# A change to a kernel

A Trainium2 kernel in raw Bass. Each change is traced through the code before it is run; then its result is given, and at the end why.

## The inputs

From the reference program:

~~~python
D_MODEL = 1024
BATCH = 1
SEQ = 512
DEPTH = 2
GRID_W = 64
CTX_LEN = 256
Q_BLOCK = 128
EPS = 1e-6
ROPE_BASE = 10000.0
H_A = 8
Q_LORA = 384
KV_LORA = 256
NOPE_A = 64
ROPE_A = 32
V_A = 64
H_B = 4
DH_B = 64
V_B = 2 * DH_B
D_FF = 2816
CONV_W = 3
QKV_B = H_B * 2 * DH_B
IN_W = Q_LORA + KV_LORA + ROPE_A + 3 * QKV_B + 2 * D_MODEL
N_EVEN = (DEPTH + 1) // 2
N_ODD = DEPTH // 2
POOL_WINDOWS = (2, 4, 8, 16)
POOL_GROUPS = 4
POOL_WIDTH = D_MODEL // 2
POOL_GDIM = POOL_WIDTH // POOL_GROUPS
SGU_GROUPS = 4
SGU_WIDTH = D_MODEL // 2
SGU_GDIM = SGU_WIDTH // SGU_GROUPS
SGU_CHUNK = 128
EVEN_IN = POOL_WIDTH + 2 * SGU_WIDTH
EVEN_MIX = POOL_WIDTH + SGU_WIDTH
NSA_HEADS = 8
NSA_KV_GROUPS = 2
NSA_HPG = NSA_HEADS // NSA_KV_GROUPS
NSA_HEAD_DIM = 64
NSA_WIDTH = NSA_HEADS * NSA_HEAD_DIM
NSA_KV_WIDTH = NSA_KV_GROUPS * NSA_HEAD_DIM
CMP_BLOCK = 32
CMP_STRIDE = 16
CMP_HIDDEN = 128
SEL_BLOCK = 64
SEL_TOPK = 16
WINDOW = 512
FORCE_SCORE = 1.0e4
ROPE_THETA = 500000.0
def setup_inputs(seed=0):
    out = dict(first_inputs(seed))
    for name, value in second_inputs(seed + 1).items():
        if name != "x":
            out[name + "_2"] = value
    return out
def setup_inputs(seed=0):
    import zlib
    import numpy as np
    out = dict(_drawn_inputs(seed))
    spreads = {}
    factors = {'g_mix': 8.0,
     'g_ffn': 3.745,
     'g_q': 8.0,
     'g_kv': 8.0,
     'lam_q1': 7.201,
     'lam_k1': 8.0,
     'lam_q2': 6.692,
     'lam_k2': 7.873,
     'g_sub': 8.0,
     'conv_b': 8.0,
     'ev_sgu_ln_b_2': 6.504,
     'od_cmp_k_pos_2': 8.0}
    for name, (base, spread) in spreads.items():
        noise = np.random.default_rng([zlib.crc32(name.encode()), seed]).standard_normal(out[name].shape)
        drawn = base * np.exp(spread * noise) if base else spread * noise
        out[name] = __import__('jax').numpy.asarray(drawn.astype(out[name].dtype))
    for name, factor in factors.items():
        out[name] = (out[name] * factor).astype(out[name].dtype)
    return out
~~~

## The kernel

This version passes the check below. Parts that the changes do not touch are left out, as marked.

~~~python
import itertools
import math
from contextlib import ExitStack
import numpy as np
from concourse import mybir
P = 128
D = 1024
DC = D // P
N_LAT, N_CTX = 512, 256
N_TOK = N_LAT + N_CTX
CTX, LAT = (0, N_CTX), (N_CTX, N_TOK)
DEPTH = 2
GRID_W = 64
EPS = 1e-6
H_A, NOPE_A, ROPE_A, V_A = 8, 64, 32, 64
# ... lines 16 to 97 left out
    for _ in range(LAYERS[name]):
# ... lines 99 to 133 left out
    def wait_ge(self, signal, *key):
        if signal.known is None:
            return
        self.wait_count(signal.sem, signal.name, signal.known[key] * signal.step)
# ... lines 138 to 143 left out
        self.name, self.views, self.signals = name, views, signals
# ... lines 145 to 159 left out
    def back(self, key, signal, *event):
        self.given[key] = signal.name, event
        return signal(*event)
# ... lines 163 to 172 left out
        self.arena, self.at, self.end = arena, start, end
# ... lines 174 to 213 left out
HEADS = [("A", h) for h in range(H_A)] + [("B", h) for h in range(H_B)]
def pairs_of(streams):
    out = []
    for n, (kind, h) in enumerate(HEADS):
        for s in streams:
            for q0 in range(s[0], s[1], 2 * P):
                keys = N_TOK if s == LAT else N_CTX
                out.append(dict(n=n, kind=kind, h=h, s=s, q0=q0, keys=keys, chunks=keys // (2 * P), i=len(out)))
    return out
# ... lines 223 to 229 left out
def head_items(layer, engine):
    streams = [LAT] if layer == DEPTH - 1 else [LAT, CTX]
    pairs = pairs_of(streams)
# ... lines 233 to 235 left out
    def pieces(n):
        kind, h = HEADS[n]
# ... lines 238 to 253 left out
        steps[-2].append(("prepare",))
        return steps
    plan = [dict(scores=[], pieces=[]) for _ in slots]
    start, at = [], 0
    for p in pairs:
        for a in range(2):
            t = 2 * p["i"] + a
            if p["i"] == 0:
                start.append(("scores", t))
                continue
            at = max(at, first[p["i"]] - 3 + a)
            plan[at]["scores"].append(("scores", t))
    scored = {t: x for x, slot in enumerate(plan) for _, t in slot["scores"]}
    for n in range(1, len(HEADS)):
        steps = pieces(n)
        lo = scored.get(2 * per_head * (n - 1) - 1, -1) + 1 if n > 1 else 0
        hi = scored[2 * per_head * n] - 1
        for i, step in enumerate(steps):
            plan[lo + i * (hi - lo) // len(steps)]["pieces"].append(step)
    gates = [[] for _ in slots]
    second_kind = first[H_A * per_head]
    for x, of_chunk in zip(GATE_AT[len(streams)], EARLY):
        for y, key in zip(x, [(m, s, g) for m, s, g in early_gates(streams) if m == of_chunk]):
            gates[second_kind + y].append(("gate",) + key)
        gates[second_kind + x[-1]].append(("prepare",))
    out = []
    for i, step in enumerate(pieces(0)):
        if i == len(streams):
            out += [("v_a", t) for t in range(N_TOK // P)]
# ... lines 283 to 289 stand in the diff
        out.append(("values", i, c))
        if c == p["chunks"] - 1 and p["kind"] == "B":
            ob.setdefault("ob_square", []).append((x, i))
# ... lines 293 to 297 left out
    for x, (i, c) in enumerate(slots):
        scores = plan[x]["scores"]
        if engine != "act":
            out += scores[0:1]
        out.append(("turn", i, c))
        out += late
        late = []
        of_norm(x, "ob_sum")
        values.append((i, c))
        if len(values) > 2:
            of_values(x, *values.pop(0))
# ... lines 309 to 315 stand in the diff
        for step in plan[x]["pieces"]:
            out += step
            late += [("late",) + y for y in step if y[0] in ("a_q", "a_k")]
        out += scores[1:]
        of_norm(x, "ob_norm")
        of_norm(x, "ob_square")
    out += late
    for x, y in enumerate(values, len(slots)):
        of_values(x, *y)
        of_norm(x, "ob_square")
    for what in ("ob_sum", "ob_root", "ob_norm"):
        of_norm(len(slots) + len(values), what)
    return out
def build(nc, dram, out, book):
    with ExitStack() as ctx:
        n_stat = 6
# ... lines 332 to 347 left out
        arena = ctx.enter_context(nc.sbuf_tensor("arena", [P, arena_n], F32))
# ... lines 349 to 358 left out
        pe, act, dve, pool, sp = (Queue() for _ in range(5))
        banks = buffers("bank", [psum[:, b * BANK:(b + 1) * BANK] for b in range(8)])
# ... lines 361 to 365 left out
        product = signal("product")
        turned = signal("turned")
        copied = signal("copied")
# ... lines 369 to 374 left out
        exped = signal("exped")
# ... lines 376 to 380 left out
        halves_sum = signal("halves_sum")
        w_lo = signal("w_lo")
        scaled = signal("scaled")
# ... lines 384 to 387 left out
        stat = signal("stat")
        weighed = signal("weighed")
# ... lines 390 to 399 left out
        pooled = signal("pool_added")
# ... lines 401 to 418 left out
        ident, ones = common(P), common(P)
        stats = common(n_stat, 6)
# ... lines 421 to 440 left out
        lam_s = lay(DEPTH, 5)
# ... lines 442 to 515 left out
        def mm3(dst, pairs, gates=()):
# ... lines 517 to 539 left out
        def act_square(site, s, c, view, **more):
            row = rows.take(act, site, s, c)[:, 0:view.shape[-1]]
            act.e.activation(row, view, ACT.Square, **more).then_inc(*squared(site, s, c))
# ... lines 543 to 554 left out
        def pool_square_summed(site, s, c, n, w, which):
            if 0 < c < n - 1:
                acc = rstd[:, which, 0:w]
                pool.wait_ge(squared, site, s, c)
                if c > 1:
                    pool.wait_ge(pooled, site, s, c - 1)
                pool.e.tensor_tensor(acc, acc, rows.at(site, s, c)[:, 0:w], ALU.add).then_inc(
                    *rows.back((site, s, c), pooled, site, s, c))
        def pe_square_summed(site, s, n, w, which):
            pe.wait_ge(pooled, site, s, n - 2)
# ... lines 565 to 586 left out
        def mine(l):
            return STREAMS[:1] if l == DEPTH - 1 else STREAMS
        def sp_setup():
            sp.e.dma_start(silu_c, dram["c_pair"].rearrange("(c p) t -> p c t", p=P)).then_inc(*c_in())
            sp.e.dma_start(ident, dram["ident"]).then_inc(*ident_in())
# ... lines 592 to 604 left out
            sp.e.dma_start(lam_q, dram["lam"][:, 0].rearrange("l p a n -> p l a n")).then_inc(*lam_in("q"))
            sp.e.dma_start(lam_k, dram["lam"][:, 1].rearrange("l p a n -> p l a n")).then_inc(*lam_in("k"))
# ... lines 607 to 627 left out
        def act_setup():
# ... lines 629 to 643 left out
            act.wait_ge(dotted, "lam")
            act.e.activation(lam_s[:, :, 2:4], lam_s[:, :, 0:2], ACT.Exp).then_inc(*exped("lam"))
            act_prepare()
        def dve_setup():
# ... lines 648 to 667 left out
            dve.e.tensor_reduce(lam_s[:, :, 0:2], lam_p, AX.X, ALU.add).then_inc(*dotted("lam"))
            dve.wait_ge(exped, "lam")
            for l in range(DEPTH):
                dve.e.scalar_tensor_tensor(
                    out=lam_s[:, l, 4:5], in0=lam_s[:, l, 3:4], scalar=-lam_inits[l], in1=lam_s[:, l, 2:3],
                    op0=ALU.add, op1=ALU.subtract).then_inc(*modded("lam", l))
# ... lines 674 to 677 left out
            dve.wait_ge(copied, "ada", ADA_ON_PE[-1])
# ... lines 679 to 682 left out
        def dve_mods(l, groups, streams):
            for g in groups:
                for s in range(streams):
                    v = mods[l][:, g * DC:(g + 1) * DC, s]
                    a = C1["b_ada"][0] + g * DC
                    dve.e.tensor_tensor(v, v, vec[:, l, a:a + DC], ALU.add).then_inc(*modded("bias", l, g, s))
        def dve_gain(l, which, g, gname, streams):
            a = C1[gname][0]
            for s in range(streams):
                dve.wait_ge(modded, "bias", l, g, s)
                dve.e.scalar_tensor_tensor(
                    out=gain[:, which, :, s], in0=mods[l][:, g * DC:(g + 1) * DC, s], scalar=1.0,
                    in1=vec[:, l, a:a + DC], op0=ALU.add, op1=ALU.mult).then_inc(*modded("gain", l, which, s))
        mod_y = {which: buffers(f"mod_{which}", v) for which, v in
                 ((0, mod_rows), (1, [arena[:, ffn_rows_at + i * T2:ffn_rows_at + (i + 1) * T2] for i in range(2)]))}
        def dve_modulate(l, which, shift_group, site):
            for i, s in enumerate(STREAMS if which == 0 else mine(l)):
# ... lines 700 to 702 left out
                for c in range(DC + 1):
                    if c < DC:
                        y = mod_y[which].take(dve, l, s, c)[:, 0:n]
                        dve.e.scalar_tensor_tensor(
                            out=y, in0=X[:, c, s[0]:s[1]], scalar=gain[:, which, c, i:i + 1], in1=rstd[:, i, 0:n],
                            op0=ALU.mult, op1=ALU.mult).then_inc(*scaled(l, which, s, c))
                    if c:
# ... lines 710 to 712 left out
                        dve.e.scalar_tensor_tensor(
                            out=lo, in0=y, scalar=mod(l, shift_group, c - 1, i), in1=hi.bitcast(F32), op0=ALU.add,
                            op1=ALU.subtract).then_inc(*mod_y[which].back((l, s, c - 1), h_lo, l, which, s, c - 1))
        def act_modulate(l, which, shift_group):
            for i, s in enumerate(STREAMS if which == 0 else mine(l)):
                for c in range(DC):
                    hi, _ = h_part(c, *s)
                    act.wait_ge(scaled, l, which, s, c)
# ... lines 721 to 732 left out
        spare = Layout(arena, wide_at, wide_at + 2 * D)
        PT.append(spare(2, 4 * P, words=split_words))
        ROWS6 = [PR[:, j, :] for j in range(3)] + [row_all[:, 0:N_TOK], rstd_all[:, 0:N_TOK], spare(N_TOK)]
        rot_r = head_lay(P, words=split_words)
        CQF, CKVF = wide_rows(Q_LORA // P, N_TOK), wide_rows(KV_LORA // P, N_TOK)
        KT = wide_rows(N_LAT)
        assert wide_rows.at <= head_lay.at - P
# ... lines 740 to 745 stand in the diff
        VA = Layout(arena, common_end, common_end + DC * N_TOK)(6, H_A, P, words=split_words)
        x_lay = Layout(arena, common_end, common_end + DC * N_TOK)
        OS_B, SQ_B = x_lay(2, N_TOK), x_lay(2, N_TOK)
# ... lines 749 to 753 left out
        def pe_latents(l):
            for name, dst, _, parts, _ in LATENTS:
                n = dst.shape[1]
                squares = []
                for blk, m0, mn in parts:
# ... lines 759 to 766 left out
                    for m in range(mn):
                        for i, s in enumerate(latent_streams(l, name)):
# ... lines 769 to 772 left out
                            if len(squares) >= len(latent_streams(l, name)):
                                pe_square(*squares.pop(0))
# ... lines 775 to 783 left out
        def act_latents(l):
            for name, dst, split, parts, _ in LATENTS:
                n = dst.shape[1]
                for blk, m0, mn in parts:
                    act_prepare()
                    for m in range(m0, m0 + mn):
                        for s in latent_streams(l, name):
# ... lines 791 to 794 left out
                            act.wait_ge(copied, name, l, m, s)
# ... lines 796 to 809 left out
            act.e.activation(KRF[kr, CTX[0]:CTX[1]], banks.at("kr", l, CTX)[kr, 0:N_CTX], ACT.Copy,
                             scale=kc("scale_a")[kr, :]).then_inc(*banks.back(("kr", l, CTX), copied, "kr", l, CTX))
            act.wait_ge(roped, l, "kr")
            act.wait_ge(copied, "kr", l, CTX)
# ... lines 814 to 820 left out
        def dve_latents(l):
# ... lines 822 to 846 left out
            dve.e.tensor_tensor(KRF[kr, lat], KRF[kr, lat], KT[kr, :], ALU.add).then_inc(*roped(l, "kr"))
            for b in range(2):
                for at in (kr, kr2):
                    dve.wait_ge(w_half, "kr", l, b, kr.start)
                    dve.e.scalar_tensor_tensor(out=KH[at, b, 1, :], in0=KRF[kr, :], scalar=1.0 / a_scale,
                                               in1=KH[kr, b, 0, :].bitcast(F32), op0=ALU.mult, op1=ALU.subtract).then_inc(
# ... lines 853 to 859 stand in the diff
            return slice((h % 2) * V_A, (h % 2) * V_A + V_A)
        def tile_of(pairs, t):
# ... lines 862 to 870 left out
        def head_ready(l, n):
            kind, h = HEADS[n]
# ... lines 873 to 876 left out
            if kind == "A":
# ... lines 878 to 893 left out
        def pe_heads(l):
# ... lines 895 to 904 left out
            for item in head_items(l, "pe"):
# ... lines 906 to 952 left out
                elif what == "scores":
# ... lines 954 to 958 left out
                    subs = [slice(0, P)] if p["kind"] == "A" else [slice(0, 64), slice(64, P)]
# ... lines 960 to 970 left out
                    for sub in range(len(subs)):
                        ins[sub].then_inc(*product("scores", l, t, sub))
                elif what == "turn":
# ... lines 974 to 980 stand in the diff
                            kt = 2 * c + x
                            ins = pe.e.transpose(ps[:, j * P:(j + 1) * P], score_rows(2 * i + a)[:, kt * P:(kt + 1) * P],
                                                 ident)
                    ins.then_inc(*turned(l, i, c))
                elif what == "values":
                    i, c = at
                    p = pairs[i]
                    n, h = p["n"], p["h"]
# ... lines 989 to 1001 stand in the diff
                        pe.wait_ge(taken, "v_a", l, 5)
                    else:
                        pe.wait_ge(taken, "v_b", l, h // 2, 5)
                    for x in range(2):
                        hi, lo = (pt[:, s, 256 * x:256 * x + 256] for s in range(2))
                        first, stop, kt = c == 0 and x == 0, last and x == 1, 2 * c + x
                        if p["kind"] == "A":
                            if not first:
                                pe.e.matmul(o[0:V_A, :], VA[:, kt, h, 0:V_A], lo, start=False, stop=False)
                            ins = pe.e.matmul(o, VA[:, kt, h, :], hi, start=first, stop=stop)
                            if first:
                                ins = pe.e.matmul(o[0:V_A, :], VA[:, kt, h, 0:V_A], lo, start=False, stop=False)
# ... lines 1014 to 1017 left out
                    ins.then_inc(*product("values", l, i, c))
# ... lines 1019 to 1032 left out
        def pair_cols(p):
            return slice(p["q0"], p["q0"] + 2 * P)
        def score_bank(p, t, sub):
            return 2 * (t % 2) if p["kind"] == "A" else 2 * sub
        def act_heads(l):
# ... lines 1038 to 1040 left out
            for item in head_items(l, "act"):
# ... lines 1042 to 1044 left out
                elif what == "a_q":
                    n, h, s = at
                    hi = q_half(n, 0)[:, s[0]:s[1]]
                    if s == LAT:
                        act.wait_ge(scaled, "q", l, n)
# ... lines 1050 to 1084 left out
                elif what == "scores":
                    t, = at
                    p, _ = tile_of(pairs, t)
                    st = stats[:, t % n_stat, :]
# ... lines 1089 to 1091 left out
                    for sub in range(1 if p["kind"] == "A" else 2):
                        b = score_bank(p, t, sub) * BANK
                        if sub and t > 1 and pairs[t // 2 - 1]["kind"] == "B":
                            act.wait_ge(weighed, l, t - 2)
                        act.wait_ge(maxed, l, t, sub)
                        row = P2[:, t % 2, :] if sub else score_rows(t)
                        act.e.activation(row[:, 0:p["keys"]], psum[:, b:b + p["keys"]], ACT.Exp, bias=st[:, sub:sub + 1],
                                         accum_out=st[:, 2 + sub:3 + sub]).then_inc(
                            *banks.back(("s0", l, t, sub), exped, l, t, sub))
                        banks.also(("s1", l, t, sub), exped, l, t, sub)
                elif what == "turn":
                    i, c = at
                    n = chunk_no[i, c]
                    if n > 2:
                        act.wait_ge(product, "values", l, *chunks[n - 3])
                    act.wait_ge(turned, l, i, c)
                    act.e.activation(PT[n % 3][:, 0, :], banks.at("turn", l, i, c), ACT.Copy).then_inc(
                        *w_half("turn", l, i, c))
                elif what == "values":
                    i, c = at
                    p = pairs[i]
                    if c == p["chunks"] - 1:
                        act.wait_ge(product, "values", l, i, c)
# ... lines 1115 to 1125 stand in the diff
                    if j > 3:
                        act.wait_ge(gate_out[j % 4], l, j - 4)
                    else:
                        act.wait_ge(product, "values", l, *[c for c in chunks if pairs[c[0]]["kind"] == "A"][-1])
                    act.wait_ge(product, "gate", l, m, s, g)
                    act.e.activation(GS[:, j % 4, 0:s[1] - s[0]], banks.at("gate", l, m, s, g)[:, 0:s[1] - s[0]], ACT.Copy
                                     ).then_inc(*banks.back(("gate", l, m, s, g), copied, "gate", l, m, s, g))
# ... lines 1133 to 1139 stand in the diff
                    n, = at
                    for s in mine(l):
                        act.wait_ge(product, "ob", l, n, s)
                        act.e.activation(SQ_B[:, n % 2, s[0]:s[1]], banks.at("ob", l, n, s)[:, 0:s[1] - s[0]], ACT.Ln,
                                         bias=eps_col, scale=1.0 / P).then_inc(*banks.back(("ob", l, n, s), logged, "ob", l, n, s))
# ... lines 1145 to 1150 stand in the diff
            qt_last = [None]
            def qt_free():
                if qt_last[0]:
                    dve.wait_ge(taken, *qt_last[0])
            def weigh(t):
# ... lines 1156 to 1166 stand in the diff
            dve.wait_ge(normed, "ckv", l, 1, CTX)
            for item in head_items(l, "dve"):
                what, at = item[0], item[1:]
                if what == "prepare":
                    dve_prepare()
                elif what == "a_q":
                    n, h, s = at
                    if s == LAT:
# ... lines 1175 to 1178 left out
                        dve.e.tensor_tensor(QT, banks.at("q", l, n, s), kc("turn_a"), ALU.mult).then_inc(
                            *banks.back(("q", l, n, s), scaled, "q", l, n))
                        qt_last[0] = "q", l, n, s
                elif what == "late" and at[0] == "a_q":
# ... lines 1183 to 1191 left out
                elif what == "late":
# ... lines 1193 to 1197 left out
                elif what == "v_a":
                    t, = at
                    dve.wait_ge(w_half, "v_a", l, t)
                    dve.e.tensor_tensor(VA[:, t, :, V_A:P], banks.at("v_a", l, t).rearrange("p (h n) -> p h n", h=H_A),
                                        VA[:, t, :, 0:V_A].bitcast(F32), ALU.subtract).then_inc(
# ... lines 1203 to 1226 left out
                elif what == "b_rope":
# ... lines 1228 to 1233 left out
                    dve.e.tensor_tensor(QT, QT, ps, ALU.add).then_inc(
# ... lines 1235 to 1238 left out
                    qt_last[0] = "qk"[g], l, n, LAT
                elif what == "scores":
                    t, = at
# ... lines 1242 to 1248 stand in the diff
                        dve.e.tensor_reduce(st[:, sub:sub + 1], psum[:, b:b + p["keys"]], AX.X, ALU.max, negate=True
                                            ).then_inc(*maxed(l, t, sub))
                elif what == "weigh":
# ... lines 1252 to 1263 stand in the diff
                        *banks.back(("turn", l, i, c), taken, "turn", l, i, c))
                elif what == "values":
                    i, c = at
# ... lines 1267 to 1283 stand in the diff
                    n, = at
                    dst = OS_B[:, n % 2, tokens_of(l)]
                    dve.wait_ge(rooted, "ob", l, n)
# ... lines 1287 to 1297 left out
        def dve_ada(slots, part, count):
            for _ in range(count):
# ... lines 1300 to 1306 left out
                for s in range(streams):
# ... lines 1308 to 1310 left out
                    dve.e.tensor_tensor_reduce(part.get("junk", rstd_all), ADA[slots[n % len(slots)]], wide[:, s, :], 1.0, 0.0, ALU.mult,
                                               ALU.add, mods[al][:, 2 * b + j, s:s + 1]).then_inc(*dotted(*dots[-1]))
# ... lines 1313 to 1323 left out
        def merge_steps(l):
            return [(m, s) for m in range(DC) for s in mine(l)]
# ... lines 1326 to 1332 stand in the diff
                if m not in EARLY:
                    w = pe_block("w_in", l, 6 + H_B + m)
# ... lines 1335 to 1431 left out
        def pool_merge(l):
            for j in range(4):
                pool.wait_ge(gate_out[j], l, len(early_gates(mine(l))) - 4 + j)
            for i, (m, s) in enumerate(merge_steps(l)):
                n = s[1] - s[0]
                pool.wait_ge(scaled, "branch", l, m, s, 1)
# ... lines 1438 to 1470 left out
        def dve_out(l):
# ... lines 1472 to 1478 left out
            for m, s in merge_steps(l):
# ... lines 1480 to 1485 left out
                dve.e.scalar_tensor_tensor(out=x, in0=banks.at("out", l, m, s)[:, 0:s[1] - s[0]], scalar=mod(l, 2, m, i),
                                           in1=x, op0=ALU.mult, op1=ALU.add).then_inc(
# ... lines 1488 to 1536 left out
        def act_ffn(l):
            steps = up_steps(l)
            for i, (half, m, s) in enumerate(steps):
# ... lines 1540 to 1542 left out
                for g in range(2):
# ... lines 1544 to 1550 left out
                    act.e.activation(y, banks.at("up", l, half, m, s, g)[:, 0:n], ACT.Identity, bias=vc(l, "conv_b", ch),
                                     scale=vc(l, "conv_w", 2 * FC + ch)).then_inc(*copied("up", l, half, m, s, g))
# ... lines 1553 to 1782 left out
        def act_evict(key, dst, func=ACT.Copy, cols=slice(0, T2), **more):
# ... lines 1784 to 2205 left out
        def act_keys():
            for br, g, half in KEY_SPLITS:
                src = (KX, KY)[br][half_at(g), :]
                act.wait_ge(pooled, "rope2", ("ks", "kw")[br])
# ... lines 2210 to 2216 left out
        def act_queries(c):
            for h in (2 * c, 2 * c + 1):
                act.wait_ge(pooled, "rope2", f"q{c}")
# ... lines 2220 to 2227 left out
        def dve_blocks(kv):
            src = (KC, VC)[kv]
            dve.wait_ge(*((pooled, "rope2", "kc") if kv == 0 else (copied, "od", "vc")))
# ... lines 2231 to 2236 left out
        def pe_compress():
# ... lines 2238 to 2246 left out
            pe.wait_ge(activated, "cmp", 0, 1)
            pe.e.matmul(ps[:, 0:64], W2[:, 0, :], row_all[:, 512:576], start=True, stop=True).then_inc(*product("cmp_k"))
            ps = banks.take(pe, "cmp_v", place=turn6.next())
            pe.wait_ge(activated, "cmp", 1, 1)
# ... lines 2251 to 2254 left out
        def act_compress():
            act_tables(GELU)
            for kv in range(2):
                ps = banks.at("cmp", kv)
                act.wait_ge(product, "cmp", kv)
                act.e.activation(cmp_bias[:, kv:kv + 1], ps[:, 2 * N_CMP:2 * N_CMP + 1], ACT.Copy).then_inc(
                    *copied("cmp_bias", kv))
                act.wait_ge(copied, "cmp_bias", kv)
# ... lines 2263 to 2297 left out
        def pe_cmp_turn():
            for b in range(2):
                ps = banks.take(pe, "cmp_turn", b, place=4 + b)
                pe.wait_ge(weighed, "cmp", b)
                for x in range(4):
                    ins = pe.e.transpose(ps[:, x * P:(x + 1) * P], PC[b][:, x * P:(x + 1) * P], ident)
                ins.then_inc(*turned("cmp", b))
        def cmp_units(view):
            return view.rearrange("p (u n) -> p u n", u=16)[:, :, 0:N_CMP]
        def dve_cmp_max():
            mask = K2["cmp_mask"][0]
            mask = con2[:, mask:mask + TT * 32].rearrange("p (t n) -> p t n", t=TT)[:, :, 0:N_CMP]
            for b in range(2):
# ... lines 2311 to 2317 left out
                ins.then_inc(*banks.back(("cmp_s", b), scaled, "cmp_mask", b))
                dve.wait_ge(scaled, "cmp_mask", b)
                dve.e.tensor_reduce(cmp_max[:, b, :], p, AX.X, ALU.max).then_inc(*maxed("cmp", b))
                dve.wait_ge(maxed, "cmp", b)
                dve.e.tensor_tensor(p, p, cmp_max[:, b, :].unsqueeze(2).broadcast_to([P, 16, N_CMP]), ALU.subtract
                                    ).then_inc(*scaled("cmp_max", b))
        def dve_cmp_weigh():
            for b in range(2):
                p = cmp_units(PC[b])
                dve.wait_ge(exped, "cmp", b)
                dve.e.tensor_reduce(cmp_sum[:, b, :], p, AX.X, ALU.add).then_inc(*stat("cmp_sum", b))
                dve.wait_ge(stat, "cmp_sum", b)
                dve.e.reciprocal(cmp_sum[:, b, :], cmp_sum[:, b, :]).then_inc(*stat("cmp_inverse", b))
                dve.wait_ge(stat, "cmp_inverse", b)
                dve.wait_ge(scaled, "nsa_gates")
                s = cmp_sum[:, b, :].rearrange("p (h t) -> p h t", h=4)
                dve.e.tensor_tensor(s, s, GT[:, :, 12 * b:12 * b + 12:3].rearrange("p t h -> p h t"), ALU.mult).then_inc(
                    *stat("cmp_gate", b))
                dve.wait_ge(stat, "cmp_gate", b)
                dve.e.tensor_tensor(p, p, cmp_sum[:, b, :].unsqueeze(2).broadcast_to([P, 16, N_CMP]), ALU.mult).then_inc(
                    *weighed("cmp", b))
        def act_cmp():
            for b in range(2):
                act.wait_ge(scaled, "cmp_max", b)
                act.e.activation(cmp_units(PC[b]), cmp_units(PC[b]), ACT.Exp).then_inc(*exped("cmp", b))
        def act_cmp_turn():
            for b in range(2):
                act.wait_ge(turned, "cmp", b)
# ... lines 2346 to 2359 left out
        def nsa_order(engine):
            first = {u: n for n, (u, c) in enumerate(chunk_list) if c == 0}
            at, after = {}, len(chunk_list)
            for i in reversed(range(len(NSA_UNITS))):
# ... lines 2364 to 2387 stand in the diff
        def pe_nsa():
            for what, *at in nsa_order("pe"):
                if what == "cmp_scores":
# ... lines 2391 to 2397 left out
                elif what == "fill":
# ... lines 2399 to 2411 left out
                elif what == "scores":
# ... lines 2413 to 2421 left out
                elif what == "turn":
                    u, c = at
                    ps = banks.take(pe, "nsa_turn", u, c, place=4 + chunk_no[u, c] % 2)
                    for a in range(2):
                        pe.wait_ge(weighed, "nsa", 2 * u + a)
# ... lines 2427 to 2453 left out
        def act_nsa():
            act_tables(ROOTS)
            for what, *at in nsa_order("act"):
# ... lines 2457 to 2467 left out
                elif what == "scores":
                    i, = at
                    st = stats[:, i % n_stat, :]
# ... lines 2471 to 2474 left out
                    for br in range(2):
                        act.e.activation(nsa_row(i, br), banks.at("nsa_s", i, br)[:, 0:nsa_row(i, br).shape[-1]], ACT.Exp,
                                         bias=st[:, br:br + 1], accum_out=st[:, 2 + br:3 + br]).then_inc(
                            *banks.back(("nsa_s", i, br), exped, "nsa", i, br))
                elif what == "weigh":
                    i, = at
                    st = stats[:, i % n_stat, :]
                    act.wait_ge(stat, "nsa_gate", i)
                    act.wait_ge(exped, "nsa", i, 1)
                    act.e.activation(nsa_row(i, 1), nsa_row(i, 1), ACT.Copy, scale=st[:, 5:6]).then_inc(*halved("nsa", i))
# ... lines 2485 to 2492 left out
                elif what == "values" and at[1] == len(nsa_chunks(at[0])) - 1:
                    u = at[0]
                    if u > 1:
                        act.wait_ge(scaled, "nsa_o", u - 2, 1)
                    act.wait_ge(product, "nsa_o", u)
                    act.e.activation(OU[0:64, 256 * (u % 2):256 * (u % 2) + 256], banks.views[6][64:P, 0:256],
                                     ACT.Copy).then_inc(*copied("nsa_o", u))
        def dve_nsa():
            for what, *at in nsa_order("dve"):
# ... lines 2502 to 2509 left out
                elif what == "scores":
# ... lines 2511 to 2513 left out
                    st = stats[:, i % n_stat, :]
                    if i >= n_stat:
                        dve.wait_ge(halved, "nsa", i - n_stat)
                    dve.wait_ge(product, "nsa_s", i, 1)
                    s = psum[:, 2 * (i % 2) * BANK:(2 * (i % 2) + 2) * BANK].rearrange("p (b n) -> p b n", b=2)
                    dve.e.tensor_reduce(st[:, 0:2], s[:, :, 0:n], AX.X, ALU.max, negate=True).then_inc(*maxed("nsa", i))
                elif what == "weigh":
                    i, = at
                    h, qt = NSA_UNITS[i]
                    st = stats[:, i % n_stat, :]
                    dve.wait_ge(exped, "nsa", i, 1)
                    dve.e.reciprocal(st[:, 4:6], st[:, 2:4]).then_inc(*stat("nsa_inverse", i))
                    dve.wait_ge(stat, "nsa_inverse", i)
                    dve.wait_ge(scaled, "nsa_gates")
                    dve.e.tensor_tensor(st[:, 4:6], st[:, 4:6], GT[:, qt, 3 * h + 1:3 * h + 3], ALU.mult).then_inc(
                        *stat("nsa_gate", i))
                    dve.wait_ge(stat, "nsa_gate", i)
                    dve.e.tensor_scalar(nsa_row(i, 0), nsa_row(i, 0), st[:, 4:5], None, ALU.mult).then_inc(
# ... lines 2532 to 2538 left out
                elif what == "values" and at[1] == len(nsa_chunks(at[0])) - 1:
                    u = at[0]
                    hp, qt = NSA_PAIRS[u]
                    dve.wait_ge(copied, "nsa_o", u)
                    for a in range(2):
                        dve.e.tensor_tensor(OY[half_at(a), hp, qt * P:(qt + 1) * P],
                                            banks.views[6][0:64, a * P:(a + 1) * P],
                                            OU[0:64, 256 * (u % 2) + a * P:256 * (u % 2) + (a + 1) * P], ALU.add).then_inc(
# ... lines 2547 to 2558 left out
        def act_odd(site):
# ... lines 2560 to 2563 left out
            act.e.activation(ident_r, ident, ACT.Copy).then_inc(*halved("ident"))
# ... lines 2565 to 2571 left out
        def dve_odd(site):
# ... lines 2573 to 2575 left out
            dve.wait_ge(copied, "od", "gt", TT - 1)
# ... lines 2577 to 2588 left out
            dve.wait_ge(scaled, "nsa_o", len(NSA_PAIRS) - 1, 1)
# ... lines 2590 to 2593 left out
        def pool_odd(site):
# ... lines 2595 to 2600 left out
            pool.wait_ge(pooled, "rope2", "q3")
# ... lines 2602 to 2613 left out
        def pe_retention():
            outs = []
            for what, h in RET_ORDER:
                x = h % 2
                if what == "s":
                    pe.wait_ge(pooled, "rope2", f"rq{h}")
                    pe.wait_ge(pooled, "rope2", f"rk{h}")
# ... lines 2621 to 2629 left out
                elif what == "o":
                    ps = banks.take(pe, "ret_o", h, place=turn6.next())
                    pe.wait_ge(copied, "od", "rv1", TT - 1)
                    pe.wait_ge(weighed, "ret", h, TT - 1)
# ... lines 2634 to 2638 left out
                elif what == "mean":
                    ps = banks.take(pe, "ret_mean", h, place=turn6.next())
                    pe.wait_ge(copied, "ret_o", h)
# ... lines 2642 to 2662 left out
        def act_retention():
            act_tables(SILU)
            for what, h in RET_ORDER:
# ... lines 2666 to 2673 left out
                elif what == "o":
                    act.wait_ge(*((scaled, "ret", h - 2) if h > 1 else (pooled, "rope2", RET_ROPE[-1][0])))
# ... lines 2676 to 2690 left out
                elif what == "split":
                    k = h
                    act.wait_ge(product, "ret_g", RET_H - 1)
                    act.wait_ge(*((scaled, "nsa_o", 4 * k + 3, 1) if k < 4 else (normed, "ret", k - 4)))
                    act.e.activation(h2_part(k, *ALL)[0], OY[:, k, :], ACT.Copy).then_inc(*h_hi("od_y", ALL, k))
        def dve_retention():
            dve.wait_ge(dec_in)
            for what, h in RET_ORDER:
                x = h % 2
                r = rstd[:, x, :]
                if what == "s":
                    for j in range(TT):
# ... lines 2703 to 2706 left out
                        dve.e.tensor_tensor(ST[:, x, j, 0:n], banks.at("ret_s", h, j)[:, 0:n], DEC[:, h, 0:n], ALU.mult
                                            ).then_inc(*banks.back(("ret_s", h, j), weighed, "ret", h, j))
                elif what == "g" and x == 0:
                    dve_prepare()
                elif what == "mean":
                    dve.wait_ge(product, "ret_mean", h)
                    dve.e.scalar_tensor_tensor(out=RO[x], in0=banks.at("ret_mean", h), scalar=-1.0 / P, in1=RO[x],
                                               op0=ALU.mult, op1=ALU.add).then_inc(
                        *banks.back(("ret_mean", h), conv, "ret", h))
                elif what == "root":
                    dve.wait_ge(rooted, "ret", h)
                    dve.e.scalar_tensor_tensor(out=r, in0=RO[x], scalar=vx("gn_g", h), in1=r, op0=ALU.mult, op1=ALU.mult
                                               ).then_inc(*scaled("ret", h))
                    dve.wait_ge(scaled, "ret", h)
                    dve.wait_ge(copied, "ret_g", h)
# ... lines 2722 to 2733 left out
        def sp_errand(what, *rest):
# ... lines 2735 to 2742 left out
                _, nk, w = block_shape(*key)
                sp.e.dma_start(raw[slot][:, 0:nk * w], flat(*key)).then_inc(*raw_in[slot](*key))
            elif what == "store_o":
# ... lines 2746 to 2752 stand in the diff
                l, n = rest
                sp.wait_ge(normed, "ob", l, n)
                sp.e.dma_start(o_store[4 + HEADS[n][1], :, tokens_of(l)], OS_B[:, n % 2, tokens_of(l)]).then_inc(
                    *ob_out[n % 2](l, n))
            elif what == "store_gate":
                l, m, s, g = rest
                j = gate_no(l, m, s, g)
                sp.wait_ge(copied, "gate", l, m, s, g)
                sp.e.dma_start(g_store[EARLY.index(m), :, g, s[0]:s[1]], GS[:, j % 4, 0:s[1] - s[0]]).then_inc(
                    *gate_out[j % 4](l, j))
            elif what == "load_gate":
# ... lines 2764 to 2770 left out
                else:
                    sp.wait_ge(product, "values", l, *chunk_numbers(pairs_of(mine(l)))[0][-1])
# ... lines 2773 to 2778 left out
            elif what == "load_wide":
                l, = rest
                chunks, _ = chunk_numbers(pairs_of(mine(l)))
                sp.wait_ge(product, "values", l, *chunks[-1])
# ... lines 2783 to 2899 left out
                act_gained(f"ffn_{l}", l, ("ev_y", "od_y")[l])
                act_glu(l)
# ... lines 2902 to 2907 stand in the diff
            for l in range(DEPTH):
                (pool_even, pool_odd)[l](f"mix_{l}")
# ... lines 2910 to 2946 left out
def const_arrays():
# ... lines 2948 to 2963 left out
        a, _ = cols[name]
# ... lines 2965 to 2999 left out
    def inv(theta, dim):
# ... lines 3001 to 3075 left out
    for _ in range(2):
# ... lines 3077 to 3084 left out
~~~

## The check

Each version is built for the chip and then run in the instruction-level simulator with its race detector on. The run must end, and the outputs must be finite and agree with the reference within bounds. A version can fail by a data race, a semaphore race, a deadlock, NaN or inf, wrong values, a read of memory that it has not written, or a refusal by the build. The simulator fills memory that was never written with NaN and refuses most reads of bytes that still belong to an earlier tile.

## Change 1, to the kernel above

~~~diff
--- before.py
+++ after.py
@@ -283,7 +283,7 @@
         out += step
         out += [("late",) + x for x in step if x[0] in ("a_q", "a_k")]
     out += start
-    second = {2 * p["i"] + a for p in pairs for a in range(2) if p["kind"] == "B"}
+    out += [("weigh", t) for _, t in start]
     late, weigh, values, ob = [], [], [], {}
     def of_values(x, i, c):
         p = pairs[i]
@@ -309,7 +309,7 @@
         if engine == "act":
             out += scores[0:1]
         out += [("weigh", t) for t in weigh]
-        weigh = [t for _, t in scores if t in second]
+        weigh = [t for _, t in scores]
         of_norm(x, "ob_root")
         out += gates[x]
         late += [("gate_out",) + y[1:] for y in gates[x] if y[0] == "gate"]
@@ -740,6 +740,7 @@
         low_lay = Layout(arena, region, half_n0)
         OS_A = low_lay(2, 2 * P)
         QT = low_lay(T2)
+        OS_HI = spare(2 * P)
         KRF = arena[:, region:region + N_TOK]
         VB = Layout(arena, half_n0, arena_n)(6, H_B, 2 * P, words=split_words)
         P2 = Layout(arena, half_n0 + 6 * H_B * 2 * P, half_n0 + (CQ.shape[2] + 2) * 2 * N_TOK)(2, N_TOK)
@@ -853,7 +854,7 @@
                         *taken("kr", l, b, at.start))
         o_store = nc.dram_tensor("o_store", (8, P, N_TOK), F32).ap()
         O_BANK = 6
-        o, inv = banks.views[O_BANK][:, 0:2 * P], banks.views[O_BANK][:, 2 * P:4 * P]
+        o = banks.views[O_BANK][:, 0:2 * P]
         o_out = [load(f"o_stored_{i}") for i in range(2)]
         ob_out = [load(f"ob_stored_{i}") for i in range(2)]
         def half_rows(h):
@@ -974,7 +975,7 @@
                     i, c = at
                     ps = banks.take(pe, "turn", l, i, c, place=gen.next())
                     for a in range(2):
-                        pe.wait_ge(*((exped, l, 2 * i + a, 0) if pairs[i]["kind"] == "A" else (weighed, l, 2 * i + a)))
+                        pe.wait_ge(weighed, l, 2 * i + a)
                     for x in range(2):
                         for a in range(2):
                             j = 2 * x + a
@@ -989,13 +990,6 @@
                     last = c == p["chunks"] - 1
                     if c == 0:
                         banks.take(pe, "o", l, i, place=O_BANK)
-                        m = V_A if p["kind"] == "A" else P
-                        for a in range(2):
-                            t = 2 * i + a
-                            pe.wait_ge(stat, "inverse", l, t)
-                            ins = pe.e.matmul(inv[0:m, a * P:(a + 1) * P],
-                                              stats[:, t % n_stat, 4:5].broadcast_to([P, m]), ident, start=True, stop=True)
-                        ins.then_inc(*product("inverse", l, i))
                     pt = PT[chunk_no[i, c] % 3]
                     pe.wait_ge(taken, "turn", l, i, c)
                     if p["kind"] == "A":
@@ -1115,11 +1109,14 @@
                         if p["kind"] == "A":
                             if i > 1:
                                 act.wait_ge(o_out[i % 2], l, i - 2)
-                            act.e.activation(OS_A[0:V_A, i % 2, :], o[V_A:P, :], ACT.Copy).then_inc(*copied("o", l, i))
+                            act.e.activation(OS_A[0:V_A, i % 2, :], o[V_A:P, :], ACT.Copy).then_inc(*copied("o_lo", l, i))
+                            act.e.activation(OS_HI[0:V_A, :], o[0:V_A, :], ACT.Copy).then_inc(
+                                *banks.back(("o", l, i), copied, "o", l, i))
                         else:
                             if p["h"] > 1:
                                 act.wait_ge(ob_out[p["n"] % 2], l, p["n"] - 2)
-                            act.e.activation(OS_B[:, p["n"] % 2, pair_cols(p)], o, ACT.Copy).then_inc(*copied("o", l, i))
+                            act.e.activation(OS_B[:, p["n"] % 2, pair_cols(p)], o, ACT.Copy).then_inc(
+                                *banks.back(("o", l, i), copied, "o", l, i))
                 elif what == "gate":
                     m, s, g = at
                     j = gate_no(l, m, s, g)
@@ -1133,7 +1130,7 @@
                 elif what == "ob_square":
                     i, = at
                     n = pairs[i]["n"]
-                    act.wait_ge(scaled, "o", l, i)
+                    act.wait_ge(copied, "o", l, i)
                     act.e.activation(SQ_B[:, n % 2, pair_cols(pairs[i])], OS_B[:, n % 2, pair_cols(pairs[i])], ACT.Square
                                      ).then_inc(*squared("ob", l, i))
                 elif what == "ob_root":
@@ -1145,6 +1142,14 @@
                     r = SQ_B[:, n % 2, tokens_of(l)]
                     act.wait_ge(logged, "ob", l, n, mine(l)[-1])
                     act.e.activation(r, r, ACT.Exp, scale=-0.5).then_inc(*rooted("ob", l, n))
+        def pool_heads(l):
+            pairs = pairs_of(mine(l))
+            for p in pairs:
+                if p["kind"] == "A":
+                    i = p["i"]
+                    dst = OS_A[0:V_A, i % 2, :]
+                    pool.wait_ge(copied, "o", l, i)
+                    pool.e.tensor_tensor(dst, dst, OS_HI[0:V_A, :], ALU.add).then_inc(*pooled("o", l, i))
         def dve_heads(l):
             pairs = pairs_of(mine(l))
             _, dve_chunks = chunk_numbers(pairs)
@@ -1156,11 +1161,17 @@
                 p, _ = tile_of(pairs, t)
                 st = stats[:, t % n_stat, :]
                 row, row2 = score_rows(t)[:, 0:p["keys"]], P2[:, t % 2, 0:p["keys"]]
+                if p["kind"] == "A":
+                    dve.wait_ge(exped, l, t, 0)
+                    dve.e.reciprocal(st[:, 4:5], st[:, 2:3]).then_inc(*stat("inverse", l, t))
+                    dve.wait_ge(stat, "inverse", l, t)
+                    dve.e.tensor_scalar(row, row, st[:, 4:5], None, ALU.mult).then_inc(*weighed(l, t))
+                    return
                 dve.wait_ge(exped, l, t, 1)
                 dve.e.reciprocal(st[:, 4:6], st[:, 2:4]).then_inc(*stat("inverse", l, t))
                 dve.wait_ge(stat, "inverse", l, t)
-                dve.e.scalar_tensor_tensor(out=st[:, 5:6], in0=st[:, 5:6], scalar=lam_s[:, l, 4:5], in1=st[:, 2:3],
-                                           op0=ALU.mult, op1=ALU.mult).then_inc(*stat("lam", l, t))
+                dve.e.tensor_scalar(row, row, st[:, 4:5], None, ALU.mult).then_inc(*stat("row", l, t))
+                dve.e.tensor_scalar(st[:, 5:6], st[:, 5:6], lam_s[:, l, 4:5], None, ALU.mult).then_inc(*stat("lam", l, t))
                 dve.wait_ge(stat, "lam", l, t)
                 dve.e.scalar_tensor_tensor(out=row, in0=row2, scalar=st[:, 5:6], in1=row, op0=ALU.mult, op1=ALU.add
                                            ).then_inc(*weighed(l, t))
@@ -1242,7 +1253,7 @@
                     p, _ = tile_of(pairs, t)
                     st = stats[:, t % n_stat, :]
                     if t >= n_stat:
-                        dve.wait_ge(product, "inverse", l, (t - n_stat) // 2)
+                        dve.wait_ge(weighed, l, t - n_stat)
                     for sub in range(1 if p["kind"] == "A" else 2):
                         b = score_bank(p, t, sub) * BANK
                         dve.wait_ge(product, "scores", l, t, sub)
@@ -1252,12 +1263,6 @@
                     weigh(*at)
                 elif what == "turn":
                     i, c = at
-                    if c == 0:
-                        if pairs[i]["kind"] == "A":
-                            for t in (2 * i, 2 * i + 1):
-                                st = stats[:, t % n_stat, :]
-                                dve.wait_ge(exped, l, t, 0)
-                                dve.e.reciprocal(st[:, 4:5], st[:, 2:3]).then_inc(*stat("inverse", l, t))
                     hi, lo = (PT[dve_chunks[i, c] % 3][:, j, :] for j in range(2))
                     dve.wait_ge(w_half, "turn", l, i, c)
                     dve.e.tensor_tensor(lo, banks.at("turn", l, i, c), hi.bitcast(F32), ALU.subtract).then_inc(
@@ -1267,17 +1272,8 @@
                     p = pairs[i]
                     if c < p["chunks"] - 1:
                         continue
-                    dve.wait_ge(copied, "o", l, i)
                     if p["kind"] == "A":
-                        dst = OS_A[0:V_A, i % 2, :]
-                        dve.e.tensor_tensor(dst, o[0:V_A, :], dst, ALU.add).then_inc(*halves_sum("o", l, i))
-                        dve.wait_ge(halves_sum, "o", l, i)
-                        dve.e.tensor_tensor(dst, dst, inv[0:V_A, :], ALU.mult).then_inc(
-                            *banks.back(("o", l, i), scaled, "o", l, i))
                         errand("store_o", l, i)
-                    else:
-                        dst = OS_B[:, p["n"] % 2, pair_cols(p)]
-                        dve.e.tensor_tensor(dst, dst, inv, ALU.mult).then_inc(*banks.back(("o", l, i), scaled, "o", l, i))
                 elif what == "gate_out":
                     errand("store_gate", l, *at)
                 elif what == "ob_norm":
@@ -1326,7 +1322,7 @@
         def pe_merge(l):
             pairs = pairs_of(mine(l))
             for i in (len(pairs) - 2, len(pairs) - 1):
-                pe.wait_ge(scaled, "o", l, i)
+                pe.wait_ge(copied, "o", l, i)
             for s in mine(l):
                 pe.wait_ge(logged, "ob", l, len(HEADS) - 1, s)
             for m in range(DC):
@@ -2364,24 +2360,25 @@
                 after = at[i] = min(first[i // 2] - 3 + i % 2, after - 1)
             assert all(at[i] >= first[i // 2 - 2] - 1 for i in at if i > 5)
             pieces = [("fill", c, j) for c in range(len(RET_IN)) for j in range(4)]
-            out, late = [("cmp_scores",), ("prepare",)], []
+            out, late, evict = [("cmp_scores",), ("prepare",)], [], []
             for x in range(min(at.values()), len(chunk_list) + 2):
                 slot = dict(scores=[("scores", i) for i in at if at[i] == x],
                             turn=[("turn",) + chunk_list[x]] if 0 <= x < len(chunk_list) else [],
                             weigh=[("weigh", i) for i in at if at[i] == x - 1],
                             values=[("values",) + chunk_list[x - 2]] if x > 1 else [],
                             cmp=[("cmp_weigh",)] * (x == -3) + [("cmp_turn",)] * (x == -1),
-                            late=late, fill=[pieces.pop(0)] if pieces else [])
-                late = []
+                            late=late, evict=evict, fill=[pieces.pop(0)] if pieces else [])
+                late, evict = [], []
                 for _, c, j in slot["fill"]:
                     if j == 3:
-                        late += [("fill_out", c)] + [("prepare",)] * (c % 2)
+                        evict += [("fill_out", c)]
+                        late += [("prepare",)] * (c % 2)
                 order = dict(pe="scores turn cmp values fill", dve="scores weigh turn cmp values late",
-                             act="turn values scores weigh cmp late")[engine]
+                             act="evict turn values scores weigh cmp late")[engine]
                 for part in order.split():
                     out += slot[part]
             assert not pieces
-            return out + late
+            return out + evict + late
         def nsa_row(i, br):
             at = (NPR[:, i % 6, br] if i % 6 < 4 else NPR_MORE[:, i % 6 - 4, br])
             return at[:, 0:(NSA_UNITS[i][1] + 1) * P]
@@ -2746,7 +2743,7 @@
                 l, i = rest
                 p = pairs_of(mine(l))[i]
                 q = slice(p["q0"], p["q0"] + 2 * P)
-                sp.wait_ge(scaled, "o", l, i)
+                sp.wait_ge(pooled, "o", l, i)
                 sp.e.dma_start(o_store[p["h"] // 2, half_rows(p["h"]), q], OS_A[0:V_A, i % 2, :]).then_inc(
                     *o_out[i % 2](l, i))
             elif what == "store_ob":
@@ -2902,6 +2899,7 @@
         def pool_program():
             pool_setup()
             for l in range(DEPTH):
+                pool_heads(l)
                 pool_merge(l)
                 pool_out(l)
                 pool_ffn(l)
~~~

### Trace

1. The hunks, in order.
   - `head_items`: every start tile gets a `weigh` item, and `weigh` now covers kind A as well as B.
   - New buffer `OS_HI = spare(2 * P)`, one slot of 256 words.
   - `inv` (second half of bank 6) is removed, with its matmuls and `product("inverse")`.
   - PE `turn` always waits `weighed`.
   - ACT evicts `o`. Kind A makes two copies (`o_lo` into OS_A, `o` into OS_HI); kind B makes one into OS_B. ACT returns the bank.
   - `ob_square` waits `copied`.
   - New `pool_heads` adds OS_HI into OS_A and increments `pooled`.
   - `weigh(t)` gains an A branch, and B scales `row` first.
   - The stats guard becomes `weighed, t - n_stat`.
   - DVE `turn` and `values` lose their reciprocals and epilogues.
   - `pe_merge` waits `copied`.
   - `nsa_order` gains an `evict` part for ACT.
   - `store_o` waits `pooled`, and `pool_program` calls `pool_heads`.

2. Does the `spare` region have room? It spans `wide_at` to `wide_at + 2 * D`, 2048 words. `spare(2, 4 * P)` takes 1024 and `spare(N_TOK)` takes 768, making 1792. Adding 256 gives exactly 2048, so it ends on the limit without passing it.

3. Is `weigh` early enough for `turn`? Scores of pair i sit no earlier than slot `first[i] - 3 + a`, and `weigh` comes one slot later, at about first-2 and first-1. DVE therefore issues it before slot first[i], where PE turns. The start tiles 0 and 1 are weighed by `out += [("weigh", t) for _, t in start]` before slot 0. DVE's weigh waits `exped, l, t, 0`, whose ACT item is also in `start`. No cycle shows here.

4. Stats slots, n_stat = 6. At t = 6 DVE waits `weighed, l, 0`, issued long before on the same queue. A late ACT read of the t-6 bias is covered, because `weigh(0)` waited for `exped`. ACT's accum_out for t = 6 follows `maxed`, which follows `weighed` 0. The columns are ordered.

5. B's weigh: the final instruction reads `row`, written by the instruction counted as `stat("row")`, but waits only `stat, "lam"`. Both increments are on the same semaphore from the same engine, whose queue is strict FIFO by the Trainium skill's PSUM page. "lam" is the later increment, so its cumulative count includes the row event. Both scaled operands have landed. The algebra also holds: row/sum1 plus row2 times lam/sum2 matches the old factoring.

6. Bank 6: PE takes "o" for pair i after the return of pair i-1, now given by ACT's last copy. ACT waits `product, "values"` on the last chunk, so both A copies read finished sums. The `o_lo` copy precedes `o` on the strict-FIFO ACT queue, and its count is lower on `copied`, so Pool's wait on `copied, "o"` covers both writes. Pool's operands OS_A and OS_HI are both in SBUF on partitions 0 to 63, which is legal.

7. OS_A across pairs: ACT at i waits `o_out[i % 2], l, i - 2`. That store waited `pooled, l, i - 2`. The two slots of OS_A are therefore guarded against Pool and the DMA.

8. OS_HI across pairs: is the single slot guarded? The run goes as follows.
   - i = 0: ACT writes OS_A[0] and OS_HI, `copied o 0`. Pool waits for it and then reads OS_HI.
   - i = 1: `if i > 1` is false, so there is no store wait. ACT waits `product, "values", l, 1, c`, writes OS_A slot 1, then writes `OS_HI[0:V_A, :]`.
   
   PE's take of bank 6 for pair 1 depends on `copied o 0`, not on Pool. So the write at i = 1 and Pool's read for i = 0 both follow `copied o 0`, and nothing printed orders them.

9. Middle trip, i = 10: ACT waits for the store of pair 8, which implies `pooled` 8. Pool's add for pair 9 reads OS_HI and increments `pooled` 9. ACT's write at 10 waits for neither `pooled` 9 nor the store of 9. The wait is one pair too old for a one-slot buffer. The last A pair, 23 in layer 0, is the same: it waits for 21 while 22 may be in progress.

10. Could another path close it? `pooled` of pair i-1 is waited by SP at `store_o`. A weight load issued on SP after that wait, and then awaited by ACT, would carry the order. Loads and `prepare` items come with pieces or gates, not with each pair. A latent pair spans three slots and a context pair one, so successive A evictions may be one slot apart. Lines inside `act_prepare` and the errand placement are left out, but such a load would have to be issued and consumed between every two A evictions. The printed schedule gives no such rhythm. PE and DVE never wait on `pooled` "o" in the printed lines. The removed DVE wait `copied o` adds no path. The suspicion stands as a write-after-read race on OS_HI.

11. Would it otherwise yield wrong values? Pool's small add normally ends well before the next eviction, several transposes and matmuls later. The numbers may come out right, but a detector that checks ordering still sees two unordered accesses.

12. OS_B and merge: `ob_square` waits `copied, "o"`, the writer of its bytes. `pe_merge` waits the last two evictions of bank 6. Both are correct, since ACT is now the last reader.

13. End of region: `load_wide` waits only the last `values`, but its SP queue has already passed every `store_o` wait on `pooled`, provided those errands precede it. OS_HI's last reader is then done.

14. NSA: ACT's `fill_out` moves to the next slot's front, after PE's fill in the preceding slot. PE's earlier work there needs only older ACT items, so no cycle appears. The DVE and PE orders drop `fill_out` except at the tail. The handlers are left out, so nothing further is claimed.

15. Weighing: space, stats, bank 6 and OS_A close. The OS_HI reuse has no closing line, and it recurs from pair 1 of layer 0, before any NSA code. The forecast is that the race detector reports ACT's OS_HI write against Pool's read of the previous pair.

Verdict before the run: it fails with a data race (chance of passing: 8 in 100).

### Result

The version failed with a data race.

~~~text
RaceCondition: Single-core race (core 0)
WRITE(arena) without proper synchronization with prior op READ(arena) which is Pool instruction #8, but this WRITE is only synchronized with Pool instructions through #6.
Prior Instruction I-28942 :  PL TensorTensor wait:S[copied]>=16 out=[dt.float32@arena_set+17159:[[36800, 64], [1, 256]]] in=[dt.float32@arena_set+17159:[[36800, 64], [1, 256]], dt.float32@arena_set+6206:[[36800, 64], [1, 256]]] op=AluOpType.add  update:S[pool_added]++1
Current Instruction I-24948 : ACT Activation out=[dt.float32@arena_set+6206:[[36800, 64], [1, 256]]] in=[dt.float32@psum_set+3072:[[4096, 64], [1, 256]], 0, 1, 0] func=ActivationFunctionType.Copy  update:S[copied]++1
~~~

## Trying a fix

Step 8 found this fault. In the message, arena offset 6206 is `OS_HI`: Pool #8 reads it as second input, and ACT's later copy overwrites it while synchronized only through Pool #6. ACT needs the previous pair's `pooled` event before reusing the one slot.

~~~diff
--- before.py
+++ after.py
@@ -1111,4 +1111,6 @@
                                 act.wait_ge(o_out[i % 2], l, i - 2)
                             act.e.activation(OS_A[0:V_A, i % 2, :], o[V_A:P, :], ACT.Copy).then_inc(*copied("o_lo", l, i))
+                            if i:
+                                act.wait_ge(pooled, "o", l, i - 1)
                             act.e.activation(OS_HI[0:V_A, :], o[0:V_A, :], ACT.Copy).then_inc(
                                 *banks.back(("o", l, i), copied, "o", l, i))
~~~

Pool's add for pair `i - 1` must finish before ACT rewrites `OS_HI` for pair `i`. That add needs only ACT's earlier `copied` event, so the wait closes no cycle, and it takes no space. The first pair of layer 1 and the earlier owners of these bytes rest on left-out ordering. A second fault in the moved `fill_out` items or the `load_wide` handover could still appear, but the repair is likely enough. Chance of passing: 82 in 100.

The patched version passed the check.

The run confirms that one wait on `pooled` of pair `i - 1` closes the race, and that the change passes whole with it; the patched version was not run on a chip. It cures the fault and keeps every part of the change. It gives up the overlap of ACT's second copy, and so of bank 6's return, with Pool's previous add. The remark on layer 1's first pair rests on left-out lines, and no hunk was tested alone.

## Why change 1 failed

The deciding rule comes from the architecture page of the Trainium skill: engines run in parallel and are ordered only through semaphores. Before the change, DVE read `o[0:V_A, :]` straight from bank 6 and returned the bank afterwards, so no staging slot existed to be rewritten early. A chip could mix pair i into pair i - 1's result; whether it does is a matter of timing, not run.

The trace in hindsight. Steps 8 and 9 decided it. The counts hold on recount: 1024 + 768 + 256 = 2048 words, 3 pairs per head in layer 0, last A pair 23. Step 14 is false in "The DVE and PE orders drop `fill_out`": PE's order, `scores turn cmp values fill`, never held `late`, so only DVE's slots lose it. Step 10 leaned on left-out lines of `act_prepare` and the errands; the result settles that no such path ordered the reported accesses. Step 11's claim that the add normally ends in time was a guess. The patched version's pass leaves no failure for steps 2 to 7 and 12 to 14 in the simulator.

To carry over. When an epilogue moves to another engine through a new staging buffer, compare the buffer's slot count with the distance of the wait before its rewrite: a wait on the reader of pair i - 2 protects two slots; with one slot, the reader of pair i - 1 must be ordered before the rewrite, by its own wait or by another chain of waits.
